# A change to a kernel

A Trainium2 kernel in raw Bass. Each change is traced through the code before it is run; then its result is given, and at the end why.

## The inputs

From the reference program:

~~~python
D_MODEL = 1024
BATCH = 1
SEQ = 128
DEPTH = 4
DEC_BATCH = 1
DEC_SEQ = 256
PAST_LEN = 128
GRID_W = 64
N_MIXERS = 3
N_GDN = (DEPTH + 2) // 3
N_GQA = (DEPTH + 1) // 3
N_MLA = DEPTH // 3
GDN_HEADS = 8
GDN_DK = 128
GDN_DV = 128
GDN_CONV = 5
GDN_CHUNK = 64
GDN_QKV = GDN_HEADS * (2 * GDN_DK + GDN_DV)
GDN_IN = GDN_QKV + GDN_HEADS * GDN_DV + 4 * GDN_HEADS
DT_MIN = 0.001
DT_MAX = 0.1
GQA_HEADS = 8
GQA_KV_HEADS = 2
GQA_GROUP = GQA_HEADS // GQA_KV_HEADS
GQA_HEAD_DIM = 128
GQA_IN = (GQA_HEADS + 2 * GQA_KV_HEADS) * GQA_HEAD_DIM
MLA_HEADS = 8
MLA_Q_LORA = 512
MLA_KV_LORA = 256
MLA_NOPE = 128
MLA_ROPE = 64
MLA_V = 128
MLA_IN = MLA_Q_LORA + MLA_KV_LORA + MLA_ROPE
N_EXPERTS = 16
N_GROUPS = 4
EXPERTS_PER_GROUP = N_EXPERTS // N_GROUPS
GROUP_SCORE_TOPK = 2
TOP_K = 2
D_EXPERT = 256
ROPE_THETA = 10000.0
Q_BLOCK = 128
ALPHA = (2 * DEPTH) ** 0.25
BETA_INIT = (8 * DEPTH) ** -0.25
NORM_EPS = 1e-6
kernel_name = "hybrid_flow_trunk_ctx_prefix_step"
~~~

The reference program's inputs, by name, type and shape:

~~~text
x_prompt: float32 [1, 128, 1024]
x_sample: float32 [1, 256, 1024]
state_gdn: float32 [1, 2, 2, 8, 128, 128]
cache_gqa_k: float32 [1, 1, 128, 2, 128]
cache_gqa_v: float32 [1, 1, 128, 2, 128]
cache_mla_ckv: float32 [1, 1, 128, 256]
cache_mla_krope: float32 [1, 1, 128, 64]
c: float32 [1, 1024]
c_ctx: float32 [1024]
w_ada: float32 [4, 1024, 6144]
b_ada: float32 [4, 6144]
ln_mix_g: float32 [4, 1024]
ln_mix_b: float32 [4, 1024]
ln_ffn_g: float32 [4, 1024]
ln_ffn_b: float32 [4, 1024]
gdn_w_in: float32 [2, 1024, 4128]
gdn_conv: float32 [2, 5, 3072]
gdn_a_log: float32 [2, 2, 8]
gdn_dt_bias: float32 [2, 2, 8]
gdn_norm_g: float32 [2, 128]
gdn_w_out: float32 [2, 1024, 1024]
gqa_w_in: float32 [1, 1024, 1536]
gqa_q_norm: float32 [1, 128]
gqa_k_norm: float32 [1, 128]
gqa_w_out: float32 [1, 1024, 1024]
mla_w_in: float32 [1, 1024, 832]
mla_q_norm: float32 [1, 512]
mla_kv_norm: float32 [1, 256]
mla_w_q_up: float32 [1, 512, 1536]
mla_w_kv_up: float32 [1, 256, 2048]
mla_w_out: float32 [1, 1024, 1024]
router_w: float32 [1024, 16]
router_b: float32 [16]
moe_w_gate: float32 [4, 16, 1024, 256]
moe_w_up: float32 [4, 16, 1024, 256]
moe_w_down: float32 [4, 16, 256, 1024]
~~~

## The kernel

This version passes the check below. Parts that the changes do not touch are left out, as marked.

~~~python
from collections import namedtuple
from contextlib import ExitStack
import numpy as np
import concourse.bass as bass
from concourse import mybir
F32 = mybir.dt.float32
F32R = mybir.dt.float32r
I32 = mybir.dt.int32
ALU = mybir.AluOpType
ACT = mybir.ActivationFunctionType
AX = mybir.AxisListType
P = 128
D = 1024
KT = D // P
CTX, LAT = 128, 256
T = CTX + LAT
# ... lines 17 to 19 left out
DEPTH = 4
# ... lines 21 to 26 left out
NE, NG, EPG = 16, 4, 4
# ... lines 28 to 38 left out
BLOCKS = 2 * NG
# ... lines 40 to 55 left out
for _p in range(3):
# ... lines 57 to 60 left out
SWEEP_TURNS = {5: 2, 11: 3, 17: 4, 19: 5, 21: 6, 23: 7}
CTXS, LATS = slice(0, CTX), slice(CTX, T)
QK_SCALE = P ** -0.5
MLA_SCALE = (P + P // 2) ** -0.5
OUT_UNITS = [UNIT] * 4
MIX_UNITS = {
    "gdn": [UNIT] * (2 * H) + OUT_UNITS,
# ... lines 68 to 74 stand in the diff
    if _x == 8:
        MOE_STEPS.append(("W", 1, 0))
    MOE_STEPS.append(("U", _x // EPG, _x % EPG))
    if _x == 0:
        MOE_STEPS.append(("W", 0, 0))
    if _x in (4, 5):
        MOE_STEPS += [("G", 1, 4 * (_x - 4) + m) for m in range(2)]
    if _late:
        MOE_STEPS.append(("S", _group, 2 * _turn))
    if _x >= 2:
        MOE_STEPS.append(("D", (_x - 2) // EPG, (_x - 2) % EPG))
    if _x in (4, 5):
        MOE_STEPS += [("G", 1, 4 * (_x - 4) + m) for m in range(2, 4)]
    if _late:
        MOE_STEPS.append(("S", _group, 2 * _turn + 1))
    if _x >= 1:
        MOE_STEPS.append(("T", (_x - 1) // EPG, (_x - 1) % EPG))
MOE_STEPS += [("D", 3, 2), ("T", 3, 3), ("D", 3, 3)] + [("S", 3, q) for q in range(4)]
MOE_UNITS = [(j, e, part) for kind, j, e in MOE_STEPS if kind in "UD" for part in ((0, 1) if kind == "U" else (2,))]
# ... lines 94 to 100 stand in the diff
        for _k in range(4 if _kind == "U" else 2):
# ... lines 102 to 107 stand in the diff
    if _kind == "W":
        _open.insert(0, ("w", _j, _e, None))
    elif _kind != "D":
        _open.append((_kind.lower(), _j, _e, None))
    elif _e == EPG - 1:
        _open.append(("y", _j, _e, None))
MOE_FOLLOW += _open
MOE_PIECES = _p
# ... lines 116 to 131 left out
        for half in range(2):
# ... lines 133 to 146 left out
    for l, kind in enumerate(KINDS):
# ... lines 148 to 176 left out
def const_table():
    c = np.zeros((P, CONST_COLS), np.float32)
    def put(name, a):
# ... lines 180 to 198 left out
    for n in (P, P // 2):
# ... lines 200 to 211 left out
        put(f"cos{n}", np.tile(np.cos(ang), (copies, 1)))
        put(f"sin{n}", np.tile(np.sin(ang), (copies, 1)))
# ... lines 214 to 231 left out
SCAN_STEPS = [(0, 0), (1, 0), (0, 1), (1, 1), (0, 2), (0, 3)]
def both_tile(t, half):
    return 3 - t if half and t else t
def scan_plan():
    plan = {}
    for r, (seg, k) in enumerate(SCAN_STEPS):
        base, size = ((CTX, LAT), (0, CTX))[seg]
        chunks = size // CHUNK
        before = SCAN_STEPS.index((seg, k - 1)) if k else None
# ... lines 241 to 266 left out
    def step(self, ins):
        ins.then_inc(self.sem, 1)
        self.n += 1
    def wait(self):
        self.eng.wait_ge(self.sem, self.base + self.n)
# ... lines 272 to 278 left out
def trunk(nc, I, O):
    unit_at, n_units = unit_plan()
    with ExitStack() as ctx:
# ... lines 282 to 299 left out
        flags = sb("flags", [P, NG, 3], I32)
        SCRATCH = 20700
        with nc.sbuf_tensor("bufo", [P, KT, T], F32) as bufo, nc.sbuf_tensor("scratch", [P, SCRATCH], F32) as scratch:
            pass
        ps = ctx.enter_context(nc.psum_tensor("ps", [P, 8, 512], F32))
# ... lines 305 to 388 left out
        e_yhi, e_ylo = sb("e_yhi", [P, D], F32R), sb("e_ylo", [P, D], F32R)
        e_put = sb("e_put", [P, 2, T], F32R)
        e_hidT = sb("e_hidT", [P, 2, 2, 2, P], F32R)
        e_hi, e_lo = sb("e_hi", [P, TT, D], F32R), sb("e_lo", [P, TT, D], F32R)
        e_pick = sb("e_pick", [P, TT, 2 * P], F32R)
        spare = bufh[:, :, :].rearrange("p k t -> p (k t)")
        e_sg, e_hid = (spare[:, o:o + 2 * DE].rearrange("p (b c) -> p b c", b=2) for o in (PIECE, PIECE + 2 * DE))
# ... lines 396 to 401 stand in the diff
        e_rs = sb("e_rs", [P, 2, TT * NE])
        rows = lnt[:, 1, :].rearrange("p (n e) -> p n e", n=8)
        e_rt = [rows[:, n, :] for n in range(8)] + [e_rs[:, n, :] for n in range(2)]
        e_sid = sb("e_sid", [P, 3, TT])
        e_cnt = sb("e_cnt", [P, NG])
        params_in, rest_in, consts_in, x_in = sems("params_in rest_in consts_in x_in")
        ring_full = [sem(f"ring_full{i}") for i in range(RING)]
        ring_free = sem("ring_free")
        cond_ready, h_act, h_dve, ax_ready, mod_ready = sems("cond_ready h_act h_dve ax_ready mod_ready")
# ... lines 411 to 434 left out
        (cs_mm, rt_part, rt_taken, rt_mm, score_ready, oh_ready, rk_mm, sid_ready, row2_mm, row2_ready, tk_mm, tk_hi, tk_lo,
         flags_ready, comb_ready) = sems(
# ... lines 437 to 440 left out
        F = moe_sems("f_")
        X = moe_sems("x_")
        x_w = sem("x_w")
        tiles_at, n_tiles = {}, 0
        for l, kind in enumerate(KINDS):
# ... lines 446 to 451 left out
        def unit(u):
            return ring[:, u % RING, :]
        def landed(eng, u, turn=0):
            eng.wait_ge(ring_full[u % RING], turn * 16 + 16 * (u // RING + 1))
# ... lines 456 to 501 left out
        def _(sp):
            first_params = PARAMS["ln_g"][0]
            sp.dma_start(par[:, 0:first_params], I["params"][:, 0:first_params]).then_inc(params_in, 16)
            def load(src, u, cols=UNIT):
                if u >= RING:
                    used(sp, u - RING)
                sp.dma_start(unit(u)[:, 0:cols], src).then_inc(ring_full[u % RING], 16)
# ... lines 509 to 517 left out
            for l, kind in enumerate(KINDS):
                u0, uo = unit_at["mix", l], unit_at["out", l]
# ... lines 520 to 556 left out
                u0 = unit_at["moe", l]
# ... lines 558 to 567 left out
        def _(pe):
# ... lines 569 to 584 left out
            def project(l, stage, first, n, rhs, banks, wait_bank, tiles=None):
                u0 = unit_at["mix" if stage == "in" else "out", l]
# ... lines 587 to 738 left out
            def gram(l, n):
# ... lines 740 to 745 left out
                for t in range(TT):
                    for half in range(2):
                        cols = slice(P * t + 64 * half, P * t + 64 * half + 64)
# ... lines 749 to 1188 left out
            def gather_piece(l, pair, m):
                at = 16 * l + 8 * pair + m
                half, q = divmod(m, 4)
                if m == 0:
                    pe.wait_ge(F["pick"], 2 * l + pair + 1)
                    pe.wait_ge(tk_hi, 2 * TT * (l + 1))
                if m == 4:
                    pe.wait_ge(tk_lo, 2 * TT * (l + 1))
                if m >= 2:
                    pe.wait_ge(F["ga_ev"], at - 1)
                out = ps[:, 5 + q % 2, :].rearrange("p (g f c) -> p g f c", g=2, f=2)
                for f in range(2):
                    ft = 2 * q + f
                    for t in range(TT):
                        last = mm(out[:, :, f, :], (e_hi, e_lo)[half][:, t, P * ft:P * ft + P], e_pick[:, t, :],
                                  start=(t == 0), stop=(t == TT - 1))
                last.then_inc(F["ga"], 1)
            def pair_weights(l, pair, comb):
                pe.wait_ge(comb_ready, l + 1)
                pe.wait_ge(row2_ready, l + 1)
# ... lines 1209 to 1214 left out
            def gather_block(n, comb_cols):
                pe.wait_ge(X["pick"], n + 1)
                for half, part in enumerate((e_hi, e_lo)):
                    for q in range(2):
                        if half:
                            pe.wait_ge(X["ga_ev"], n * 4 + q + 1)
                        for ft in range(4 * q, 4 * q + 4):
                            for t in range(TT):
                                last = mm(ps[:, 5 + q, P * (ft % 4):P * (ft % 4) + P],
                                          part[:, t, P * ft:P * ft + P], x_pick[:, t, :],
                                          start=(t == 0), stop=(t == TT - 1))
                        last.then_inc(X["ga"], 1)
                for t in range(TT):
                    last = mm(ps[:, 7, 96:100], x_pick[:, t, :].bitcast(F32), comb_cols(t),
                              start=(t == 0), stop=(t == TT - 1))
                last.then_inc(X["ga"], 1)
            def transpose_hidden(S, n, b):
                pe.wait_ge(S["hid"], n + 1)
                for m in range(2):
                    last = nc.tensor.transpose(ps[:, 2, 256 * b + P * m:256 * b + P * m + P],
                                               e_hid[:, b, P * m:P * m + P], ident)
                last.then_inc(S["tr"], 1)
# ... lines 1237 to 1242 left out
            def down(S, n, p, e, k):
                b = p % SPLITS
                pe.wait_ge(S["whi"], n + 1)
                pe.wait_ge(S["wlo"], n + 1)
                for y in range(2):
                    cols = slice(512 * y, 512 * y + 512)
                    last = split_products(ps[:, 3 + y, :], [e_hidT[:, e % 2, part, k, :] for part in range(2)],
                                          e_whi[:, b, cols], e_wlo[:, b, cols],
                                          e == 0 and k == 0, e == EPG - 1 and k == 1, S is F and p % 2 == 1 and y == 0)
                last.then_inc(S["wfree"], 1)
            def scatter_piece(S, n, q, put, banks, first_of_two):
                for ft in (2 * q, 2 * q + 1):
                    if ft % 4 == 0:
                        pe.wait_ge(S["yhi"], 2 * n + ft // 4 + 1)
                        pe.wait_ge(S["ylo"], 2 * n + ft // 4 + 1)
                    if ft >= len(banks):
                        pe.wait_ge(S["sc_ev"], n * KT + (ft - len(banks) + 1))
# ... lines 1260 to 1267 stand in the diff
                pe.wait_ge(S["whi"], n + 1)
                pe.wait_ge(S["wlo"], n + 1)
                for m in range(2):
                    kt, cols = 2 * k + m, slice(512 * m, 512 * m + 512)
                    last = split_products(ps[:, e % 2, :], [e_hs[:, j, part, kt, :] for part in range(2)],
# ... lines 1273 to 1278 stand in the diff
                    wait_h(pe, 2 * l + 1, kt)
                    g = kt % 4
                    last = mm(ps[32 * g:32 * g + 32, 4, 0:T], router_w[:, kt, :], bufh[:, kt, :],
                              start=(kt < 4), stop=(kt >= 4))
                last.then_inc(rt_part, 1)
                def token_tile(n):
                    half, t = n // TT, n % TT
# ... lines 1286 to 1299 left out
                token_tile(2)
                oh = e_rt[8][:, 0:TT * NG].rearrange("p (t g) -> p t g", t=TT)
                pe.wait_ge(oh_ready, l + 1)
                mm(ps[:, 2, 64:76], C("before"), e_rt[8][:, 0:TT * NG], start=True, stop=False, skip_group_check=True)
                mm(ps[:, 2, 68:76], ones, e_rt[8][:, 0:2 * NG], start=False, stop=False, skip_group_check=True)
                mm(ps[:, 2, 72:76], ones, e_rt[8][:, 0:NG], start=False, stop=True,
                   skip_group_check=True).then_inc(rk_mm, 1)
# ... lines 1307 to 1312 stand in the diff
                last.then_inc(rk_mm, 1)
                if ada:
                    pe.wait_ge(mod_ready, ADA_AT["mid", l] + 2)
                for t in range(TT):
# ... lines 1317 to 1358 stand in the diff
                        gather_piece(l, j, e)
                    elif kind == "W":
                        pair_weights(l, j, comb)
                    elif kind == "U":
                        if e == 0 and j % 2 == 0:
                            pe.wait_ge(F["ga_ev"], 16 * l + 8 * (j // 2) + 8)
                        for k in range(4):
                            p = MOE_PIECE_OF["U", j, e, k]
                            gate_up(F, MOE_PIECES * l + p, p, HS_OF[j], e, k)
                    elif kind == "T":
                        transpose_hidden(F, n, e % 2)
                    elif kind == "D":
                        pe.wait_ge(F["thi"], n + 1)
                        pe.wait_ge(F["tlo"], n + 1)
                        for k in range(2):
                            p = MOE_PIECE_OF["D", j, e, k]
                            down(F, MOE_PIECES * l + p, p, e, k)
# ... lines 1376 to 1381 stand in the diff
            for S in (F, X):
                pe.sem_inc(S["wfree"], SPLITS)
            pe.wait_ge(params_in, 16)
            pe.wait_ge(cond_ready, 1)
            for n in range(4):
                for x in range(2):
                    ada_unit(n, 2 * n + x, x, START_BANKS[n % 2])
            pe.wait_ge(rest_in, 16)
            for l, kind in enumerate(KINDS):
# ... lines 1391 to 1394 left out
                layer_norm(2 * l + 1, bufx, bufh, lambda k: pe.wait_ge(F["sc_ev"], KT * (NG * l + NG - 1) + k + 1),
                           ("tail", l) if l + 1 < DEPTH else None)
        @block.scalar
        def _(act):
            op = nc.scalar.activation
            a = Chain(act, chain_a)
            def copy(out, in_, **kw):
                return op(out, in_, ACT.Copy, **kw)
# ... lines 1403 to 1413 left out
            def layer_norm(n, rbuf, sqbuf, stage=None):
                op(lnr[:, 7:8], C("eps"), ACT.Sqrt)
                act.wait_ge(mean_mm, n + 1)
                copy(lnt[:, 0, :], ps[:, 5, 0:T]).then_inc(mean_taken, 1)
# ... lines 1418 to 1421 left out
                copy(lnt[:, 1, :], ps[:, 5, 0:T]).then_inc(var_taken, 1)
# ... lines 1423 to 1435 left out
            def head_raw(l, n, m):
# ... lines 1437 to 1445 left out
                copy(g_cin[:, m, 4 + CTX:4 + T], ps[:, bank, LATS]).then_inc(raw_in, 1)
# ... lines 1447 to 1483 left out
            def v_copy(l, n):
                nn = li_of[l] * H + n
                act.wait_ge(v_tr, nn + 1)
                copy(g_vt2[:, n % 2, :, :].rearrange("p t c -> p (t c)"), ps[:, 4, 0:T]).then_inc(kv_tok, 1)
# ... lines 1488 to 1502 left out
            def gdn(l):
                li = li_of[l]
                act.wait_ge(ab_mm, 2 * li + 1)
                copy(lnt[:, 0, :], ps[:, 4, 0:T]).then_inc(ab_act, 1)
# ... lines 1507 to 1530 left out
                if l:
                    act.wait_ge(ax_ready, 2 * l + 1)
# ... lines 1533 to 1537 left out
            def taken(hh, job):
                dst, bank = INVERSE_COPY[job], INVERSE[job][2]
                act.wait_ge(inv_mm, hh * JOBS + INVERSE_AT[job] + 1)
                copy(g_inv[dst].rearrange("p d t c -> p (d t c)"), ps[:, bank, 0:T // 2]).then_inc(inv_cp, 1)
            def cross_taken(hh):
                act.wait_ge(inv_mm, hh * JOBS + INVERSE_AT[13] + 1)
                copy(g_crossed.rearrange("p t c -> p (t c)"), ps[:, INVERSE[13][2], 0:TT * 32]).then_inc(inv_cp, 1)
# ... lines 1545 to 1609 left out
            def sweep(l, scale_of, fill, joint):
                a0, h0 = att_at[l], att_at[l] // TT
                act.wait_ge(ax_ready, 2 * l + 1)
# ... lines 1613 to 1617 left out
                def head_out(h):
                    act.wait_ge(pv_mm, a0 + TT * h + TT)
                    copy(bufo[:, h, :], ps[:, 4, 0:T]).then_inc(oh_ev, 1)
# ... lines 1621 to 1638 left out
            def gqa_taken(pos):
# ... lines 1640 to 1642 left out
                if t < H:
                    copy(q_qkv[:, t, :], ps[:, bank, 0:T], scale=R("gqa_q")).then_inc(raw_ev, 1)
                else:
                    copy(q_qkv[:, t, :], ps[:, bank, 0:T]).then_inc(raw_ev, 1)
# ... lines 1647 to 1652 left out
            def gqa(l):
# ... lines 1654 to 1660 left out
                for kv in range(2):
# ... lines 1662 to 1664 left out
                    copy(q_vall[:, kv, 2:4, :], src[:, 1:3, :]).then_inc(vt_ev, 1)
# ... lines 1666 to 1690 left out
            def mla(l):
                def taken(n, bank):
                    if n < 4:
                        copy(m_c[:, n, :], ps[:, bank, 0:T], scale=R("mla_q")[:, n:n + 1]).then_inc(raw_ev, 1)
                    else:
                        copy(m_c[:, n, :], ps[:, bank, 0:T]).then_inc(raw_ev, 1)
# ... lines 1697 to 1702 left out
                copy(m_kr, ps[:, 2, 0:T]).then_inc(raw_ev, 1)
# ... lines 1704 to 1726 left out
            def gathered_piece(l, pair, m):
                at = 16 * l + 8 * pair + m
                half, q = divmod(m, 4)
                act.wait_ge(F["ga"], at + 1)
                slots = e_hs[:, 0:2] if pair == 0 else e_hs[:, 0:3:2]
                copy(slots[:, :, half, 2 * q:2 * q + 2, :].rearrange("p g f c -> p g (f c)"),
                     ps[:, 5 + q % 2, :].rearrange("p (g c) -> p g c", g=2)).then_inc(F["ga_ev"], 1)
            def gathered_block(n):
                for half in range(2):
                    for q in range(2):
                        act.wait_ge(X["ga"], n * 5 + 2 * half + q + 1)
                        copy(e_hs[:, 0, half, 4 * q:4 * q + 4, :].rearrange("p k c -> p (k c)"),
                             ps[:, 5 + q, :]).then_inc(X["ga_ev"], 1)
            def split_high(S, n, p, w):
                act.wait_ge(S["wfree"], n + 1)
                copy(e_whi[:, p % SPLITS, :], w).then_inc(S["whi"], 1)
            def gate_silu(S, used_pieces, e):
                act.wait_ge(S["wfree"], used_pieces)
                op(e_sg[:, e % 2, :], ps[:, e % 2, 0:DE], ACT.Silu).then_inc(S["sg"], 1)
            def hidden_t(S, n, e):
                act.wait_ge(S["tr"], n + 1)
                b = e % 2
                copy(e_hidT[:, b, 0, :, :].rearrange("p f c -> p (f c)"),
                     ps[:, 2, 256 * b:256 * b + 256]).then_inc(S["thi"], 1)
# ... lines 1751 to 1757 stand in the diff
                act.wait_ge(rt_mm, l + 1)
                op(e_rt[0], ps[:, 2, 0:TT * NE], ACT.Sigmoid).then_inc(score_ready, 1)
                for n in range(2 * TT):
                    half, t = n // TT, n % TT
# ... lines 1762 to 1769 stand in the diff
                    with act.Fori(0, NG) as g:
                        for b in range(2):
                            n = g * 2 + (2 * NG * l + b)
                            more = act.value_load(flags[0:1, g, b:b + 1], min_val=0, max_val=1)
                            with act.If(more > 0):
                                gathered_block(n)
                                for e in range(EPG):
                                    before = n * (EPG * PIECES) + SPLITS
                                    for k in range(PIECES):
# ... lines 1779 to 1782 left out
                                        if p:
                                            act.wait_ge(X["wlo"], n * (EPG * PIECES) + p)
                                        src = I["moe"][g * EPG + (NE * l + e), :, k * PIECE:(k + 1) * PIECE]
                                        act.dma_start(spare[:, 0:PIECE], src).then_inc(x_w, 16)
                                        act.wait_ge(x_w, (n * (EPG * PIECES) + (p + 1)) * 16)
                                        split_high(X, n * (EPG * PIECES) + p, p, spare[:, 0:PIECE])
                                y_high(X, n * (EPG * PIECES) + (SPLITS + EPG * PIECES))
                                act.wait_ge(X["sc_ev"], n * KT + KT)
                                copy(e_sg[:, 0, 0:1], C("eps"))
                            with act.Else():
                                act.sem_inc(X["ga_ev"], 4)
                                act.sem_inc(X["whi"], EPG * PIECES)
                                act.sem_inc(X["sg"], EPG)
                                act.sem_inc(X["thi"], EPG)
                                act.sem_inc(X["yhi"], 2)
                                act.sem_inc(x_w, 16 * EPG * PIECES)
                with act.Else():
                    act.sem_inc(X["ga_ev"], BLOCKS * 4)
                    act.sem_inc(X["whi"], BLOCKS * EPG * PIECES)
                    act.sem_inc(X["sg"], BLOCKS * EPG)
# ... lines 1803 to 1825 stand in the diff
               ACT.Silu).then_inc(cond_ready, 1)
            act.wait_ge(x_in, 16)
            act.wait_ge(mod_ready, 2)
            first_modulated(0, 4)
            act.wait_ge(mod_ready, 4)
            first_modulated(4, H_ACT)
            act.wait_ge(rest_in, 16)
# ... lines 1833 to 1839 left out
        def _(dve):
            V = nc.vector
            v = Chain(dve, chain_v)
            tt_, ts_, stt = V.tensor_tensor, V.tensor_scalar, V.scalar_tensor_tensor
# ... lines 1844 to 1864 left out
            def residual(l, src, rbuf, ready):
                dve.wait_ge(ax_ready, 2 * l + 1)
# ... lines 1867 to 1872 left out
            def layer_norm(n, rbuf, stage=None):
# ... lines 1874 to 1876 left out
                else:
                    dve.wait_ge(F["sc_ev"], KT * NG * (n // 2 + 1))
                for q in range(4):
                    tiles = rbuf[:, 2 * q:2 * q + 2, :]
                    tt_(tiles, tiles, spread(ps[:, 6, 0:T], 2), ALU.subtract).then_inc(centred, 1)
# ... lines 1882 to 1884 left out
                V.reciprocal(lnr[:, 4:4 + TT], lnr[:, 0:TT]).then_inc(root_ready, 1)
                dve.wait_ge(centred, 4 * n + 4)
                dve.wait_ge(root_all, n + 1)
                for k in range(KT):
                    tt_(bufo[:, k, :], rbuf[:, k, :], ps[:, 6, 0:T], ALU.mult).then_inc(normed, 1)
# ... lines 1890 to 1903 left out
            def gdn(l):
# ... lines 1905 to 1928 left out
                ts_(g_all[:, 2, :, :], g_tmp[:, 0, :, :], -1.0, None, ALU.mult).then_inc(cum_ready, 1)
# ... lines 1930 to 1989 left out
            def k_reciprocal(l, n, part):
                nn = li_of[l] * H + n
                dve.wait_ge(nrm_dev, nn + 1)
                cols = slice(P * part, P * part + P)
                v.step(V.reciprocal(g_kr[:, cols], g_kr[:, cols]))
            def k_scale(l, n):
# ... lines 1996 to 1999 left out
                tt_(k, k, g_kr, ALU.mult).then_inc(qk_ready, 1)
            def strictly_before(l, n):
# ... lines 2002 to 2007 left out
                tt_(g_n, g_n, both(products[:, :, 64:P]), ALU.mult).then_inc(n_done, 1)
# ... lines 2009 to 2024 left out
            def o_reciprocal(l, h, part):
                hh = li_of[l] * H + h
                dve.wait_ge(o_dev, hh + 1)
                cols = slice(P * part, P * part + P)
                v.step(V.reciprocal(g_ro[:, cols], g_ro[:, cols]))
            def o_scale(l, h):
# ... lines 2031 to 2036 left out
                tt_(bufo[:, h, :], g_o, bufo[:, h, :], ALU.mult).then_inc(head_done, 1)
            def blocks_turned(l, n):
                nn = li_of[l] * H + n
                dve.wait_ge(nd_done, 2 * nn + 1)
                V.transpose(flat("ndt"), flat("nd")).then_inc(inv_x, 1)
# ... lines 2042 to 2102 left out
            def scan(l, h):
# ... lines 2104 to 2112 left out
                def states(r):
                    for d in range(2):
# ... lines 2115 to 2117 left out
                        if s.first and s.seg:
                            if hh:
                                dve.wait_ge(st_out, hh * 16)
                            V.tensor_copy(state, ps[:, s.bank, 3 * P:4 * P]).then_inc(s_done, 1)
                            continue
                        if s.before is not None:
                            dve.wait_ge(s_done, hh * 10 + S_ORDER[s.before, d] + 1)
# ... lines 2125 to 2158 left out
            def sweep(l, joined, scale_of, joint):
                a0 = att_at[l]
                def weights(n):
# ... lines 2162 to 2173 left out
                    ts_(pb, pb, a_st[:, n % 2, 3:4], None, ALU.mult).then_inc(p_done, 1)
# ... lines 2175 to 2183 left out
            def rotate(dst, x, bank, rows, cos, sin, before):
                if before:
                    dve.wait_ge(rot_done, before)
# ... lines 2187 to 2193 left out
            def gqa_pair_ready(p):
# ... lines 2195 to 2199 left out
                V.reciprocal(roots, roots).then_inc(at_normed, 1)
            def gqa(l):
# ... lines 2202 to 2208 left out
                for kv in range(2):
                    V.tensor_copy(q_kall[:, kv, 0:CTX], q_qkv[:, H + kv, CTXS]).then_inc(own_ready, 1)
# ... lines 2211 to 2218 left out
            def mla(l):
# ... lines 2220 to 2233 left out
                for n in range(2):
                    V.tensor_copy(m_ckv[:, n, 0:CTX], m_c[:, 4 + n, CTXS]).then_inc(own_ready, 1)
                    V.tensor_copy(m_ckv[:, n, P + PAST:NK], m_c[:, 4 + n, LATS]).then_inc(own_ready, 1)
# ... lines 2237 to 2241 left out
                V.reciprocal(m_root, m_root).then_inc(at_normed, 1)
# ... lines 2243 to 2247 left out
            def route(l):
                ada = l < DEPTH - 1
                score, sel, t1, t2, t3, o1, o2, comb, oh, m3 = e_rt
# ... lines 2251 to 2255 left out
                hi = t1[:, 0:24].rearrange("p (g a) -> p g a", a=2)
                lo = t2[:, 0:24].rearrange("p (g a) -> p g a", a=2)
# ... lines 2258 to 2281 left out
                one_hot(ohg, gs, NG, C("first4"), m3[:, 0:TT]).then_inc(oh_ready, 1)
                dve.wait_ge(oh_ready, l + 1)
                def low_part(n):
                    half, t = n // TT, n % TT
                    cols = slice(512 * half, 512 * half + 512)
                    dve.wait_ge(tk_hi, 2 * TT * l + n + 1)
                    tt_(e_lo[:, t, cols], ps[:, TOKEN_BANKS[n % len(TOKEN_BANKS)], :], e_hi[:, t, cols].bitcast(F32),
                        ALU.subtract).then_inc(tk_lo, 1)
# ... lines 2290 to 2293 left out
                dve.wait_ge(rk_mm, 2 * l + 1)
                rank = ps[:, 2, 64:76].rearrange("p (t g) -> p t g", t=TT)
                slot = t1[:, 0:12].rearrange("p (t g) -> p t g", t=TT)
                v.step(tt_(slot, rank, spread(C("group_off"), TT), ALU.add))
                v.wait()
                v.step(tt_(slot, slot, ohg, ALU.mult))
                v.wait()
# ... lines 2301 to 2314 stand in the diff
                v.step(tt_(tmp4, sel4, wide(oh[:, 0:TT * NG], EPG), ALU.mult))
                v.step(ts_(m3[:, 16:16 + TT * NG], oh[:, 0:TT * NG], BIG, -BIG, ALU.mult, ALU.add))
                v.wait()
                v.step(tt_(tmp4, tmp4, wide(m3[:, 16:16 + TT * NG], EPG), ALU.add))
                v.wait()
                v.step(one_hot(as16(o1), as16(t2), NE, C("first16"), m3[:, 0:TT]))
                v.wait()
# ... lines 2322 to 2327 left out
                v.step(tt_(o1, o1, score, ALU.mult))
                v.wait()
                v.step(V.tensor_reduce(m3[:, 0:TT], as16(o1), AX.X, ALU.add))
                v.wait()
                v.step(V.reciprocal(m3[:, 3:3 + TT], m3[:, 0:TT]))
                v.wait()
                v.step(tt_(as16(comb), as16(o1), wide(m3[:, 3:3 + TT], NE), ALU.mult))
# ... lines 2335 to 2341 stand in the diff
                    v.wait()
                for t in range(TT):
                    last = ts_(e_pick[:, t, :], C("iota"), e_sid[:, 2 * pair, t:t + 1], None, ALU.is_equal)
                last.then_inc(F["pick"], 1)
            def pick_block(column):
                base = C("block_base")[:, bass.ds(column, 1)]
                v.step(ts_(e_sid[:, 1, :], e_sid[:, 0, :], base, None, ALU.subtract))
# ... lines 2349 to 2353 left out
            def put_back(j):
                ts_(e_put[:, j % 2, :], e_sidrow, C("block_slot")[:, j:j + 1], None, ALU.is_equal)
# ... lines 2356 to 2359 left out
            def block_weights(n):
                dve.wait_ge(X["ga"], n * 5 + 5)
# ... lines 2362 to 2368 left out
            def split_low(S, n, p, w):
                b = p % SPLITS
                dve.wait_ge(S["whi"], n + 1)
                return tt_(e_wlo[:, b, :], w, e_whi[:, b, :].bitcast(F32), ALU.subtract)
            def hidden_low(S, n, e):
                dve.wait_ge(S["thi"], n + 1)
                b = e % 2
                tt_(e_hidT[:, b, 1, :, :], ps[:, 2, 256 * b:256 * b + 256].rearrange("p (f c) -> p f c", f=2),
                    e_hidT[:, b, 0, :, :].bitcast(F32), ALU.subtract).then_inc(S["tlo"], 1)
            def y_low(S, n):
# ... lines 2379 to 2385 stand in the diff
                    for seg, cols in enumerate((CTXS, LATS)):
# ... lines 2387 to 2397 stand in the diff
                    with dve.Fori(0, NG) as g:
                        v.enter(g, 4)
                        for b in range(2):
                            n = g * 2 + (2 * NG * l + b)
                            more = dve.value_load(flags[0:1, g, b:b + 1], min_val=0, max_val=1)
                            before = v.n
                            with dve.If(more > 0):
                                pick_block(g * 2 + (NG + b))
                                block_weights(n)
                                for e in range(EPG):
                                    for k in range(PIECES):
# ... lines 2409 to 2412 left out
                                        split_low(X, n * (EPG * PIECES) + p, p, spare[:, 0:PIECE]).then_inc(X["wlo"], 1)
# ... lines 2414 to 2416 left out
                                dve.wait_ge(X["sc_ev"], n * KT + KT)
                                V.memset(e_cnt[:, 0:1], 0.0)
                            with dve.Else():
                                dve.sem_inc(chain_v, v.n - before)
                                dve.sem_inc(X["pick"], 1)
                                dve.sem_inc(X["wlo"], EPG * PIECES)
                                dve.sem_inc(X["tlo"], EPG)
                                dve.sem_inc(X["hid"], EPG)
                                dve.sem_inc(X["ylo"], 2)
                                dve.sem_inc(X["sc_ev"], KT)
                    v.leave(NG)
                with dve.Else():
                    dve.sem_inc(chain_v, v.n - before_all[1])
                    dve.sem_inc(X["pick"], BLOCKS)
                    dve.sem_inc(X["wlo"], BLOCKS * EPG * PIECES)
                    dve.sem_inc(X["tlo"], BLOCKS * EPG)
                    dve.sem_inc(X["hid"], BLOCKS * EPG)
# ... lines 2434 to 2439 stand in the diff
                        w = unit(unit_at["moe", l] + p // 2)[:, PIECE * (p % 2):PIECE * (p % 2) + PIECE]
                        split_low(F, MOE_PIECES * l + p, p, w).then_inc(F["wlo"], 1)
                    elif kind == "w":
# ... lines 2443 to 2448 stand in the diff
                        hidden_low(F, n, e)
# ... lines 2450 to 2455 stand in the diff
                        if e == 3 and j < 2:
                            put_back(j + 2)
            dve.wait_ge(params_in, 16)
            for s in (1, 4):
                rows = b_ada[:, :, KT * s:KT * s + 2 * KT]
                v.step(ts_(rows, rows, 1.0, None, ALU.add))
            v.wait()
# ... lines 2463 to 2478 left out
        def _(pool):
            G = nc.gpsimd
            p = Chain(pool, chain_p)
            def scale_residual(n):
                if n == 0:
# ... lines 2484 to 2486 left out
                    last.then_inc(ax_ready, 1)
# ... lines 2488 to 2492 left out
                last.then_inc(ax_ready, 1)
            def next_scales(n):
                l, which = (n + 1) // 2, (n + 1) % 2
                if l < DEPTH:
# ... lines 2497 to 2504 left out
                    G.tensor_tensor(gb[:, 1, :, :], gb[:, 1, :, :], rows[:, 0, :, :], ALU.add).then_inc(gb_ready, 1)
                else:
                    G.memset(h_gb[:, 0, 0, 0, 0:1], 0.0).then_inc(gb_ready, 1)
            def gdn(l):
# ... lines 2509 to 2513 left out
                G.memset(g_cin, 0.0).then_inc(pad_zero, 1)
# ... lines 2515 to 2525 left out
            def output_sum(l, h):
                hh = li_of[l] * H + h
                pool.wait_ge(o_sq, hh + 1)
                G.tensor_tensor(g_osq, g_osq, g_qsq[:, h % 2, :], ALU.add).then_inc(o_sum, 1)
# ... lines 2530 to 2556 left out
            def head_start(l, n):
# ... lines 2558 to 2568 left out
                G.tensor_tensor(near, near, spare, ALU.add).then_inc(nd_done, 1)
# ... lines 2570 to 2572 left out
                G.tensor_tensor(far, far, x, ALU.add).then_inc(nd_done, 1)
                pool.wait_ge(nd_done, 2 * nn + 2)
                G.tensor_tensor(x, near, spread(C("cid"), 2 * TT), ALU.add).then_inc(x1_done, 1)
# ... lines 2576 to 2607 left out
def layout(x_prompt, x_sample, state_gdn, cache_gqa_k, cache_gqa_v, cache_mla_ckv, cache_mla_krope,
# ... lines 2609 to 2636 left out
    gate_up = np.concatenate([gate, up], axis=3).transpose(0, 2, 1, 3).reshape(DEPTH * NE, P, -1)
    down = moe_w_down.reshape(DEPTH * NE, 2, P, D).transpose(0, 2, 1, 3).reshape(DEPTH * NE, P, -1)
# ... lines 2639 to 2674 left out
~~~

## The check

Each version is built for the chip and then run in the instruction-level simulator with its race detector on. The run must end, and the outputs must be finite and agree with the reference within bounds. A version can fail by a data race, a semaphore race, a deadlock, NaN or inf, wrong values, a read of memory that it has not written, or a refusal by the build. The simulator fills memory that was never written with NaN and refuses most reads of bytes that still belong to an earlier tile.

## Change 1, to the kernel above

~~~diff
--- before.py
+++ after.py
@@ -68,7 +68,7 @@
     "gqa": [UNIT] * 6 + OUT_UNITS,
     "mla": [UNIT] * 3 + [KT * P] + [3 * 4 * P, 2 * 4 * P] * 4 + OUT_UNITS,
 }
-MOE_STEPS = [("G", 0, m) for m in range(8)]
+MOE_STEPS = []
 for _x in range(NE):
     _group, _turn = divmod(_x - 6, EPG)
     _late = _x >= 6 and _turn < 2
@@ -94,7 +94,7 @@
 PIECE = UNIT // 2
 PIECES = EXPERT // PIECE
 SPLITS = 3
-MOE_FOLLOW, MOE_PIECE_OF = [], {}
+MOE_FOLLOW, MOE_PIECE_OF = [("g", 0, m, None) for m in range(4)], {}
 _open, _p = [], 0
 for _kind, _j, _e in MOE_STEPS:
     if _kind in "UD":
@@ -102,6 +102,9 @@
             MOE_FOLLOW.append(("P", _j, _e, _p))
             MOE_PIECE_OF[_kind, _j, _e, _k] = _p
             _p += 1
+            if _p == 1:
+                MOE_FOLLOW.append(("r", 0, 0, None))
+                MOE_FOLLOW += [("g", 0, _m, None) for _m in range(4, 8)]
             if _k == 1:
                 MOE_FOLLOW += _open
                 _open = []
@@ -396,6 +399,7 @@
         e_hs = sb("e_hs", [P, 3, 2, KT, P], F32R)
         x_pick = e_hs[:, 2, 0, 0:TT, :]
         x_put = e_hs[:, 2, 1, 0:TT, :].rearrange("p a b -> p (a b)")
+        x_yhi, x_ylo = (e_hs[:, 1, half, :, :].rearrange("p k c -> p (k c)") for half in range(2))
         e_whi, e_wlo = sb("e_whi", [P, SPLITS, PIECE], F32R), sb("e_wlo", [P, SPLITS, PIECE], F32R)
         e_cs = sb("e_cs", [P, 2, EPG])
         e_sidrow = lnt[:, 0, :]
@@ -1260,8 +1264,9 @@
                     elif first_of_two is not None:
                         pe.wait_ge(S["sc_ev"], first_of_two)
                     b = banks[ft % len(banks)]
-                    mm(ps[:, b, 0:T], e_yhi[:, P * ft:P * ft + P], put, start=True, stop=False)
-                    mm(ps[:, b, 0:T], e_ylo[:, P * ft:P * ft + P], put,
+                    hi, lo = (e_yhi, e_ylo) if S is F else (x_yhi, x_ylo)
+                    mm(ps[:, b, 0:T], hi[:, P * ft:P * ft + P], put, start=True, stop=False)
+                    mm(ps[:, b, 0:T], lo[:, P * ft:P * ft + P], put,
                        start=False, stop=True).then_inc(S["sc"], 1)
             def gate_up(S, n, p, j, e, k):
                 b = p % SPLITS
@@ -1273,6 +1278,45 @@
                                           e_whi[:, b, cols], e_wlo[:, b, cols], kt == 0, kt == KT - 1,
                                           S is F and p % 2 == 1 and m == 0)
                 last.then_inc(S["wfree"], 1)
+            def crowded_blocks(l, comb):
+                pe.wait_ge(flags_ready, l + 1)
+                crowded = pe.value_load(flags[0:1, 0, 2:3], min_val=0, max_val=1)
+                with pe.If(crowded > 0):
+                    pe.wait_ge(F["yhi"], 2 * NG * (l + 1))
+                    pe.wait_ge(F["ylo"], 2 * NG * (l + 1))
+                    pe.wait_ge(F["sc_ev"], KT * (NG * (l + 1) - 1))
+                    with pe.Fori(0, NG) as g:
+                        for b in range(2):
+                            n = g * 2 + (2 * NG * l + b)
+                            more = pe.value_load(flags[0:1, g, b:b + 1], min_val=0, max_val=1)
+                            with pe.If(more > 0):
+                                gather_block(n, lambda t: comb[:, t, bass.ds(g * EPG, EPG)])
+                                pe.wait_ge(X["ga_ev"], n * 4 + 4)
+                                for e in range(EPG):
+                                    for k in range(PIECES):
+                                        p = PIECES * e + k
+                                        if k < 4:
+                                            gate_up(X, n * (EPG * PIECES) + p, p, 0, e, k)
+                                        else:
+                                            if k == 4:
+                                                transpose_hidden(X, n * EPG + e, e % 2)
+                                                pe.wait_ge(X["thi"], n * EPG + (e + 1))
+                                                pe.wait_ge(X["tlo"], n * EPG + (e + 1))
+                                            down(X, n * (EPG * PIECES) + p, p, e, k - 4)
+                                for q in range(4):
+                                    scatter_piece(X, n, q, x_put, (5, 6), None)
+                                pe.wait_ge(X["sc_ev"], n * KT + KT)
+                                pe.nop()
+                            with pe.Else():
+                                pe.sem_inc(X["ga"], 5)
+                                pe.sem_inc(X["tr"], EPG)
+                                pe.sem_inc(X["wfree"], EPG * PIECES)
+                                pe.sem_inc(X["sc"], KT)
+                with pe.Else():
+                    pe.sem_inc(X["ga"], BLOCKS * 5)
+                    pe.sem_inc(X["tr"], BLOCKS * EPG)
+                    pe.sem_inc(X["wfree"], BLOCKS * EPG * PIECES)
+                    pe.sem_inc(X["sc"], BLOCKS * KT)
             def moe(l):
                 ada = l < DEPTH - 1
                 for kt in range(KT):
@@ -1307,6 +1351,8 @@
                 token_tile(3)
                 token_tile(4)
                 token_tile(5)
+                for m in range(4):
+                    gather_piece(l, 0, m)
                 pe.wait_ge(sid_ready, l + 1)
                 for t in range(TT):
                     last = mm(ps[:, 2, 80:84], ones, oh[:, t, :], start=(t == 0), stop=(t == TT - 1))
@@ -1317,42 +1363,9 @@
                     last = mm(ps[:, 7, P + P * t:2 * P + P * t], e_sid[:, 0, t:t + 1].to_broadcast([P, P]), ident,
                               start=True, stop=True)
                 last.then_inc(row2_mm, 1)
+                for m in range(4, 8):
+                    gather_piece(l, 0, m)
                 comb = e_rt[7].rearrange("p (t e) -> p t e", t=TT)
-                pe.wait_ge(flags_ready, l + 1)
-                crowded = pe.value_load(flags[0:1, 0, 2:3], min_val=0, max_val=1)
-                with pe.If(crowded > 0):
-                    with pe.Fori(0, NG) as g:
-                        for b in range(2):
-                            n = g * 2 + (2 * NG * l + b)
-                            more = pe.value_load(flags[0:1, g, b:b + 1], min_val=0, max_val=1)
-                            with pe.If(more > 0):
-                                gather_block(n, lambda t: comb[:, t, bass.ds(g * EPG, EPG)])
-                                pe.wait_ge(X["ga_ev"], n * 4 + 4)
-                                for e in range(EPG):
-                                    for k in range(PIECES):
-                                        p = PIECES * e + k
-                                        if k < 4:
-                                            gate_up(X, n * (EPG * PIECES) + p, p, 0, e, k)
-                                        else:
-                                            if k == 4:
-                                                transpose_hidden(X, n * EPG + e, e % 2)
-                                                pe.wait_ge(X["thi"], n * EPG + (e + 1))
-                                                pe.wait_ge(X["tlo"], n * EPG + (e + 1))
-                                            down(X, n * (EPG * PIECES) + p, p, e, k - 4)
-                                for q in range(4):
-                                    scatter_piece(X, n, q, x_put, (5, 6), None)
-                                pe.wait_ge(X["sc_ev"], n * KT + KT)
-                                pe.nop()
-                            with pe.Else():
-                                pe.sem_inc(X["ga"], 5)
-                                pe.sem_inc(X["tr"], EPG)
-                                pe.sem_inc(X["wfree"], EPG * PIECES)
-                                pe.sem_inc(X["sc"], KT)
-                with pe.Else():
-                    pe.sem_inc(X["ga"], BLOCKS * 5)
-                    pe.sem_inc(X["tr"], BLOCKS * EPG)
-                    pe.sem_inc(X["wfree"], BLOCKS * EPG * PIECES)
-                    pe.sem_inc(X["sc"], BLOCKS * KT)
                 for kind, j, e in MOE_STEPS:
                     n = NE * l + EPG * j + e
                     if kind == "G":
@@ -1376,6 +1389,8 @@
                     else:
                         n = NG * l + j
                         if e == 0:
+                            if j == NG - 1:
+                                crowded_blocks(l, comb)
                             pe.wait_ge(F["ga_ev"], 16 * l + 16)
                         scatter_piece(F, n, e, e_put[:, j % 2, :], (6, 0, 1, 2) if j == NG - 1 else (5, 6),
                                       n * KT if n else None)
@@ -1751,7 +1766,7 @@
             def y_high(S, used_pieces):
                 act.wait_ge(S["wfree"], used_pieces)
                 for y in range(2):
-                    copy(e_yhi[:, 512 * y:512 * y + 512], ps[:, 3 + y, :]).then_inc(S["yhi"], 1)
+                    copy((e_yhi if S is F else x_yhi)[:, 512 * y:512 * y + 512], ps[:, 3 + y, :]).then_inc(S["yhi"], 1)
             def moe(l):
                 act.wait_ge(rt_part, l + 1)
                 copy(lnt[:, 1, :], ps[:, 4, 0:T]).then_inc(rt_taken, 1)
@@ -1762,8 +1777,26 @@
                     act.wait_ge(tk_mm, 2 * TT * l + n + 1)
                     copy(e_hi[:, t, 512 * half:512 * half + 512], ps[:, TOKEN_BANKS[n % len(TOKEN_BANKS)], :])\
                         .then_inc(tk_hi, 1)
-                act.wait_ge(row2_mm, l + 1)
-                copy(e_sidrow, ps[:, 7, P:P + T]).then_inc(row2_ready, 1)
+                u0 = unit_at["moe", l]
+                for kind, j, e, p in MOE_FOLLOW:
+                    n = NE * l + EPG * j + e
+                    before = MOE_PIECES * l + SPLITS
+                    if kind == "P":
+                        u = u0 + p // 2
+                        if p % 2 == 0:
+                            landed(act, u)
+                        split_high(F, MOE_PIECES * l + p, p, unit(u)[:, PIECE * (p % 2):PIECE * (p % 2) + PIECE])
+                    elif kind == "r":
+                        act.wait_ge(row2_mm, l + 1)
+                        copy(e_sidrow, ps[:, 7, P:P + T]).then_inc(row2_ready, 1)
+                    elif kind == "g":
+                        gathered_piece(l, j, e)
+                    elif kind == "u":
+                        gate_silu(F, before + MOE_PIECE_OF["U", j, e, 3] + 1, e)
+                    elif kind == "t":
+                        hidden_t(F, n, e)
+                    elif kind == "y":
+                        y_high(F, before + MOE_PIECE_OF["D", j, e, 1] + 1)
                 act.wait_ge(flags_ready, l + 1)
                 crowded = act.value_load(flags[0:1, 0, 2:3], min_val=0, max_val=1)
                 with act.If(crowded > 0):
@@ -1803,23 +1836,6 @@
                     act.sem_inc(X["thi"], BLOCKS * EPG)
                     act.sem_inc(X["yhi"], 2 * BLOCKS)
                     act.sem_inc(x_w, BLOCKS * 16 * EPG * PIECES)
-                u0 = unit_at["moe", l]
-                for kind, j, e, p in MOE_FOLLOW:
-                    n = NE * l + EPG * j + e
-                    before = MOE_PIECES * l + SPLITS
-                    if kind == "P":
-                        u = u0 + p // 2
-                        if p % 2 == 0:
-                            landed(act, u)
-                        split_high(F, MOE_PIECES * l + p, p, unit(u)[:, PIECE * (p % 2):PIECE * (p % 2) + PIECE])
-                    elif kind == "g":
-                        gathered_piece(l, j, e)
-                    elif kind == "u":
-                        gate_silu(F, before + MOE_PIECE_OF["U", j, e, 3] + 1, e)
-                    elif kind == "t":
-                        hidden_t(F, n, e)
-                    elif kind == "y":
-                        y_high(F, before + MOE_PIECE_OF["D", j, e, 1] + 1)
             act.wait_ge(params_in, 16)
             copies = [P, KT, 16, 2]
             op(silc[:, :, :].rearrange("p k (o s) -> p k o s", s=2), cond.rearrange("p k (o s) -> p k o s", o=1).to_broadcast(copies),
@@ -2301,14 +2317,6 @@
                 V.tensor_reduce(e_sid[:, 0, :], slot, AX.X, ALU.add).then_inc(sid_ready, 1)
                 dve.wait_ge(sid_ready, l + 1)
                 pick_pair(0)
-                dve.wait_ge(rk_mm, 2 * l + 2)
-                v.step(V.tensor_copy(e_cnt[:, :], ps[:, 2, 80:84]))
-                v.wait()
-                for b in range(2):
-                    ts_(flags[:, :, b], e_cnt[:, :], float(P * (b + 1)), None, ALU.is_gt)
-                v.step(V.tensor_reduce(m3[:, 46:47], e_cnt[:, :], AX.X, ALU.max))
-                v.wait()
-                ts_(flags[:, 0, 2:3], m3[:, 46:47], float(P), None, ALU.is_gt).then_inc(flags_ready, 1)
                 for n in range(2, 2 * TT):
                     low_part(n)
                 sel4, tmp4 = sel.rearrange("p (n e) -> p n e", e=EPG), t2.rearrange("p (n e) -> p n e", e=EPG)
@@ -2335,7 +2343,16 @@
                 v.wait()
                 V.tensor_copy(m3[:, 40:41], comb[:, 0:1]).then_inc(comb_ready, 1)
                 dve.wait_ge(comb_ready, l + 1)
-                dve.wait_ge(row2_ready, l + 1)
+            def crowded_flags(l):
+                m3 = e_rt[9]
+                dve.wait_ge(rk_mm, 2 * l + 2)
+                v.step(V.tensor_copy(e_cnt[:, :], ps[:, 2, 80:84]))
+                v.wait()
+                for b in range(2):
+                    ts_(flags[:, :, b], e_cnt[:, :], float(P * (b + 1)), None, ALU.is_gt)
+                v.step(V.tensor_reduce(m3[:, 46:47], e_cnt[:, :], AX.X, ALU.max))
+                v.wait()
+                ts_(flags[:, 0, 2:3], m3[:, 46:47], float(P), None, ALU.is_gt).then_inc(flags_ready, 1)
             def pick_pair(pair):
                 if pair:
                     v.step(ts_(e_sid[:, 2, :], e_sid[:, 0, :], -2.0 * T * pair, None, ALU.add))
@@ -2379,7 +2396,8 @@
                 for y in range(2):
                     dve.wait_ge(S["yhi"], 2 * n + y + 1)
                     cols = slice(512 * y, 512 * y + 512)
-                    tt_(e_ylo[:, cols], ps[:, 3 + y, :], e_yhi[:, cols].bitcast(F32), ALU.subtract).then_inc(S["ylo"], 1)
+                    hi, lo = (e_yhi, e_ylo) if S is F else (x_yhi, x_ylo)
+                    tt_(lo[:, cols], ps[:, 3 + y, :], hi[:, cols].bitcast(F32), ALU.subtract).then_inc(S["ylo"], 1)
             def scattered(S, l, n, q, banks):
                 for ft in (2 * q, 2 * q + 1):
                     dve.wait_ge(S["sc"], n * KT + ft + 1)
@@ -2387,11 +2405,7 @@
                         last = stt(bufx[:, ft, cols], ps[:, banks[ft % len(banks)], cols], mrow(l, 5, ft, seg),
                                    bufx[:, ft, cols], ALU.mult, ALU.add)
                     last.then_inc(S["sc_ev"], 1)
-            def moe(l):
-                route(l)
-                dve.wait_ge(ax_ready, 2 * l + 2)
-                put_back(0)
-                put_back(1)
+            def crowded_blocks(l):
                 crowded = dve.value_load(flags[0:1, 0, 2:3], min_val=0, max_val=1)
                 before_all = (v.base, v.n)
                 with dve.If(crowded > 0):
@@ -2434,6 +2448,8 @@
                     dve.sem_inc(X["ylo"], 2 * BLOCKS)
                     dve.sem_inc(X["sc_ev"], BLOCKS * KT)
                 dve.wait_ge(X["sc_ev"], KT * BLOCKS * (l + 1))
+            def moe(l):
+                route(l)
                 for kind, j, e, p in MOE_FOLLOW:
                     n = NE * l + EPG * j + e
                     if kind == "P":
@@ -2443,6 +2459,11 @@
                         pair_weights(l, j)
                         if j == 0:
                             pick_pair(1)
+                            dve.wait_ge(row2_ready, l + 1)
+                            put_back(0)
+                            put_back(1)
+                            crowded_flags(l)
+                            dve.wait_ge(ax_ready, 2 * l + 2)
                     elif kind == "u":
                         hidden(F, n, j % 2, e)
                     elif kind == "t":
@@ -2450,6 +2471,8 @@
                     elif kind == "y":
                         y_low(F, NG * l + j)
                     elif kind == "s":
+                        if e == 0 and j == NG - 1:
+                            crowded_blocks(l)
                         if e == 0 and l + j:
                             dve.wait_ge(F["sc_ev"], KT * (NG * l + j))
                         scattered(F, l, NG * l + j, e, (6, 0, 1, 2) if j == NG - 1 else (5, 6))
~~~

### Trace

1. Hunks in order.
- `MOE_STEPS` loses its eight leading ("G",0,m). `MOE_FOLLOW` starts with g0..g3, and after piece 0 gets "r" and g4..g7.
- `x_yhi, x_ylo` are views of `e_hs[:, 1, half]`, used by the X path of `scatter_piece`, `y_high` and `y_low`.
- PE: `crowded_blocks` moves from before the steps to ("S",3,0), with three new F waits. Gathers 0..3 move before `sid_ready`, and 4..7 after `row2_mm`.
- ACT: the F loop runs before the crowded block; the `e_sidrow` copy becomes "r".
- DVE: the flag code moves to `crowded_flags`, called at w0. `row2_ready`, `put_back(0/1)` and `ax_ready` move there as well. `crowded_blocks` runs at s(3,0).

2. Follow list by hand. U(0,0) gives P0; `_p == 1` then appends r, g4..g7; then P1, P2, P3. `_open` becomes [u00], and W inserts w0 in front: [w0, u00]. U(0,1) gives P4, P5, and at `_k == 1` flushes w0, u00. The full order is g0-3, P0, r, g4-7, P1..P5, w0, u00. `_p == 1` holds once only. DVE has no arm for "g" or "r", so it passes them over.

3. Can the start deadlock? PE gather 0 waits `F["pick"]` 2l+1, which comes from `pick_pair(0)`. DVE issues that after its own `sid_ready`, which needs `rk_mm` 2l+1, issued earlier on PE. It also waits `tk_hi`, all from ACT before g0. Gathers 2 and 3 wait for `ga_ev` at-1, that is 16l+1 and 16l+2, met by g0 and g1. ACT P0 needs `wfree` n+1, met through the initial SPLITS and the previous layer. r needs `row2_mm`, after gather 3 on PE. Gather 4 needs `tk_lo` 6(l+1): DVE low parts 2..5 follow `pick_pair(0)` without depending on `row2_mm` any more. PE W needs `comb_ready` and `row2_ready`; r precedes g4. U(0,0) needs `ga_ev` 16l+8, from g4..g7 before P1. No cycle.

4. Are gather banks 5 and 6 free earlier? Previously gather 0 followed `flags_ready`, set before low parts 2..5; it now follows pick, at the same place in DVE order relative to them. Token-bank readers are thus as pending as before. A wait now passed later is `mod_ready` ADA_AT+2. It stands directly before the row matmuls to bank 7, but the mid-layer ada banks lie in left-out lines. The printed lines show no reader of 5 or 6 at that point; layer-norm readers of those banks precede `wait_h`. Nothing printed conflicts, and a small unknown remains.

5. The counts in `ps[:, 2, 80:84]` are read much later. Does a transpose overwrite them? T(0,0) writes bank 2 columns 0..255. It waits `S["hid"]` n+1, set by u00 on DVE. On DVE w0 precedes u00, and w0 holds `crowded_flags`, whose `tensor_copy` is followed by `v.wait()`. U(0,0) and U(0,1) write banks 0 and 1. The read comes before the overwrite, and before any simultaneous bank access by T.

6. The removed DVE wait on `rk_mm` 2l+2 also held DVE behind PE's read of `oh`. Later printed route writes go to e_lo, t2, o1, comb and m3; `oh` is only read. `e_sid[:, 0]`, read by the row matmuls, is not rewritten; `pick_pair(1)` writes row 2 and `pick_block` row 1. m3 is not a PE operand. Closed on the printed lines.

7. `put_back` reads `e_sidrow` after `dve.wait_ge(row2_ready, l + 1)`. PE's first scatter waits `ylo`, which DVE produces after w0. `ax_ready` precedes every "s". Flags: DVE loads them at s(3,0) with no direct wait. `y_low` waited for `yhi`, whose chain runs through wfree, thi, tr and hid, and hid was set by a DVE instruction after the flag write; the engine queue is strict FIFO (the Trainium skill, PSUM page). PE and ACT wait `flags_ready`.

8. Does X overwrite live F data?
- `pick_block` writes `e_hs` slot 2, used by group 3. DVE is past `y_low` for j=3, hence past `wfree` of the last down; PE matmuls complete in program order (the Trainium skill, TensorE page), so gate_up reads have finished.
- `x_yhi` occupies slot 1, group 1's, also done. X gathers go to slot 0, and `x_put` to slot 2 half 1. They are disjoint.
- `e_yhi`/`e_ylo` keep group 3 while X uses the new views, [P, 8, 128] flattened to [P, 1024] in F32R, as the old operands were.
- Who writes the views first? `y_high(X)` then `y_low(X)`; PE waits X yhi and ylo before reading. Block n+1 overwrites slot 1 only after ACT's and DVE's `X["sc_ev"]` n*KT+KT.
- Weights: ACT's X split into `e_whi` follows `gathered_block`, hence PE's X matmuls, which come after all F downs.

9. PSUM in X. PE waits F yhi and ylo 2NG(l+1): for l=0 that is 8, all four groups evacuated from banks 3 and 4. `F["sc_ev"]` KT*3 = 24 for l=0 says groups 0..2 left banks 5 and 6. DVE has done s(2,*) before s(3,0), so 24 arrives. Banks 0, 1, 2: the last F silu, hidden, thi and tlo reads precede the last down. Group 3 then scatters over 6, 0, 1, 2; a taken X block ends with PE waiting `X["sc_ev"]`, so bank 6 and the hidden banks are read out.

10. `bufx` read-modify-write: X's `scattered` waits `X["sc"]`, after PE saw group 2's `sc_ev`. After X, DVE waits `X["sc_ev"]` KT*BLOCKS*(l+1), then `F["sc_ev"]` KT*(NG l+3). So both neighbours are ordered.

11. Data X needs late: `e_hi`, `e_lo`, comb in `lnt[:, 1]`, `e_sidrow` in `lnt[:, 0]`. Nothing printed rewrites them before the next layer norm. Whether next-layer prefetch overlays `e_hi` is in left-out lines. The weight DMA into `spare[:, 0:PIECE]` lies below `e_sg`, and bufh's router reads are long past.

12. Chain count: the else arm's `sem_inc(chain_v, ...)` follows earlier steps. `pick_pair` and `crowded_flags` each step and then wait; `v.enter(g, 4)` is unchanged. Pair weights are partly left out, so this closes only for printed lines.

13. Forecast: no printed access is left open. The riskiest is the late read of bank 2 columns 80:84, closed by w0 preceding u00 on DVE and by `pe.wait_ge(S["hid"], n + 1)`. The remaining risk is left-out prefetch or ada banks. A pass is expected.

Verdict before the run: it passes the check (chance of passing: 77 in 100).

### Result

The version failed with a data race.

~~~text
RaceCondition: Single-core race (core 0)
WRITE(e_put) without proper synchronization with prior op READ(bufo) which is Pool instruction #155, but this WRITE is only synchronized with Pool instructions through #149.
Prior Instruction I-32814 :  PL TensorScalarPtr wait:S[normed]>=6 out=[dt.float32@bufx_set+1920:[[3072, 128], [1, 384]]] in=[dt.float32@bufo_set+1920:[[3072, 128], [1, 384]], dt.float32@x_gb_set+5:[[128, 128], [1, 1]], dt.float32@x_gb_set+69:[[128, 128], [1, 1]]] op0=AluOpType.mult reverse0=False op1=AluOpType.add reverse1=False apply_transpose=False is_tensor_scalar_addr=False is_scalar_tensor_tensor=False is_tensor_tensor_scan=False negate_second_output=False 
Current Instruction I-26680 : DVE TensorScalarPtr wait:S[row2_ready]>=1 out=[dt.float32r@e_put_set:[[768, 128], [1, 384]]] in=[dt.float32@lnt_set:[[768, 128], [1, 384]], dt.float32@con_set+3036:[[3076, 128], [1, 1]]] op0=AluOpType.is_equal reverse0=False op1=AluOpType.bypass reverse1=False apply_transpose=False is_tensor_scalar_addr=False is_scalar_tensor_tensor=False is_tensor_tensor_scan=False negate_second_output=False 
~~~

## Trying a fix

DVE writes `e_put` in `put_back(0)`, having waited `S[row2_ready]>=1`, while Pool's #155 may still read the `bufo` tile at +1920; DVE is synchronized with Pool only through #149. The message shows that the two tensors share bytes. Pool scales the normalized tiles out of `bufo` and reports completion in `ax_ready`. The old `moe` waited for `ax_ready` 2l+2 before both `put_back` calls. The change placed that wait after them and after `crowded_flags`; `row2_ready` comes from PE and ACT and says nothing of Pool. With `e_put` left on these bytes, a repair must order both writes after Pool's reads of the shared bytes. Moving the wait ahead of them inside w0 does so and keeps pieces 0 to 5 early. `put_back(j + 2)` already follows the wait.

~~~diff
--- before.py
+++ after.py
@@ -2461,8 +2461,8 @@
                             pick_pair(1)
                             dve.wait_ge(row2_ready, l + 1)
+                            dve.wait_ge(ax_ready, 2 * l + 2)
                             put_back(0)
                             put_back(1)
                             crowded_flags(l)
-                            dve.wait_ge(ax_ready, 2 * l + 2)
                     elif kind == "u":
                         hidden(F, n, j % 2, e)
~~~

The count 2l+2 is the one the passing kernel used before the same writes, so both `put_back` calls now follow Pool's reads. No new cycle appears: the old order already stopped DVE here before any follow entry, and Pool needed no flag. `split_low` of pieces 0 to 5 still precedes the wait, but DVE reached `e_put` without a report on `e_wlo`. A second fault in the late crowded block or in left-out overlays remains possible. Chance of passing: 82 in 100.

The patched version passed the check.

The patched version passed, not run on a chip; that confirms the moved wait closes the race and closes no cycle. It cures the fault. With `e_put` left on these bytes, the two writes have to stand behind Pool's reads; `crowded_flags`, which touches no `e_put`, is now held behind the same wait without needing it for this race. That `ax_ready` reports Pool's reads of `bufo` rests partly on left-out lines of `scale_residual`, as does the forecast's "Pool needed no flag". No other printed place needs mending.

## Why change 1 failed

A buffer laid over the bytes of an earlier one may be written only after the last preceding read or write of those bytes through the earlier one, by whichever engine. That follows from the message and the code. The `ax_ready` wait had kept more than one order: it stood before the `bufx` updates and before the first writes of `e_put`. On a chip the harm is real in kind: the Trainium skill's architecture page calls unsynchronized access to the same memory a hazard.

The trace in hindsight. Step 7 went wrong. It checked `put_back` only for its input, `e_sidrow`, and for its PE reader, and then wrote that "`ax_ready` precedes every "s"". It took `ax_ready` to protect `bufx` alone and did not ask whose bytes `e_put` takes over.

The overlay is not spelled out in the printed lines, but it was hinted at: `sb("e_put", [P, 2, T], F32R)` is declared after the `with nc.sbuf_tensor("bufo", ...)` block, whose body is `pass` and which thereby releases the space. The changed order of the wait and the two calls was visible in the diff.

Step 3 says that low parts 2..5 do not depend on `row2_mm` "any more", but they never did: the wait removed ahead of them was `dve.wait_ge(rk_mm, 2 * l + 2)`, and PE raises that count before `row2_mm`. Its finding of no cycle is not affected. Step 13's "no printed access is left open" is false because of step 7: the write of `e_put` was open.

To carry over. When a change moves a write ahead of a wait that used to stand before it, check what that wait protected for the written buffer's bytes, earlier tenants of an overlaid allocation included, and not only for the data named beside it.
